# A change to a kernel

A Trainium2 kernel in raw Bass. Each change is traced through the code before it is run; then its result is given, and at the end why.

## The inputs

From the reference program:

~~~python
D_MODEL = 2048
BATCH = 1
SEQ = 256
DEPTH = 1
CHUNK = 64
HEAD_DIM = 128
SWA_Q_HEADS = 8
SWA_KV_HEADS = 2
WINDOW = 128
WINDOW_CHUNKS = WINDOW // CHUNK
SB_HEADS = 8
SB_BLOCK = 128
DN_HEADS = 8
DN_CONV = 4
SWA_Q_W = SWA_Q_HEADS * HEAD_DIM
SWA_KV_W = SWA_KV_HEADS * HEAD_DIM
SB_W = SB_HEADS * HEAD_DIM
DN_W = DN_HEADS * HEAD_DIM
IN_WIDTHS = (SWA_Q_W, SWA_KV_W, SWA_KV_W,
             SB_W, SB_W, SB_W,
             3 * DN_W, DN_HEADS, DN_HEADS, DN_W,
             D_MODEL, D_MODEL, D_MODEL)
N_IN = sum(IN_WIDTHS)
N_GROUPS = 4
EXPERTS_PER_GROUP = 8
N_EXPERTS = N_GROUPS * EXPERTS_PER_GROUP
TOP_K = 2
D_EXPERT = 512
MOE_BLOCK = 128
PLE_DIM = 256
kernel_name = "hybrid_swa_stickbreak_gdn_hiermoe"
~~~

The reference program's inputs, by name, type and shape:

~~~text
x: float32 [1, 256, 2048]
p: float32 [1, 1, 256, 256]
mix_norm: float32 [1, 2048]
w_in: float32 [1, 2048, 14864]
swa_q_norm: float32 [1, 128]
swa_k_norm: float32 [1, 128]
swa_sinks: float32 [1, 8]
sb_q_norm: float32 [1, 128]
sb_k_norm: float32 [1, 128]
dn_conv: float32 [1, 4, 3072]
dn_a_log: float32 [1, 8]
dn_dt_bias: float32 [1, 8]
dn_out_norm: float32 [1, 128]
w_branch_a: float32 [1, 1024, 2048]
w_branch_b: float32 [1, 1024, 2048]
w_branch_c: float32 [1, 1024, 2048]
w_out: float32 [1, 2048, 2048]
ffn_norm: float32 [1, 2048]
w_group: float32 [1, 2048, 4]
b_group: float32 [1, 4]
w_router: float32 [1, 2048, 32]
b_router: float32 [1, 32]
w_e_gate: float32 [1, 32, 2048, 512]
w_e_up: float32 [1, 32, 2048, 512]
w_e_down: float32 [1, 32, 512, 2048]
ple_norm: float32 [1, 2048]
w_ple_gate: float32 [1, 2048, 2048]
w_ple_proj: float32 [1, 256, 2048]
~~~

## The kernel

This version passes the check below. Parts that the changes do not touch are left out, as marked.

~~~python
import concourse.bass as bass
from concourse import mybir
from contextlib import ExitStack
F32 = mybir.dt.float32
F32R = mybir.dt.float32r
I32 = mybir.dt.int32
ALU = mybir.AluOpType
ACT = mybir.ActivationFunctionType
AX = mybir.AxisListType
ds = bass.ds
P = 128
D = 2048
KT = D // P
S = 256
TT = S // P
CH = 64
NCH = S // CH
NH = 8
# ... lines 19 to 21 left out
GATE = 8720
N_IN = GATE + 3 * D
NE, NG, EPG = 32, 4, 8
# ... lines 25 to 28 left out
HS = P ** -0.5
EPS = 1e-6
BIG = 1e30
F_NGC, F_BETA, F_BEG, F_KD, F_SINK, F_EGL, F_CONV = 0, 2, 4, 6, 8, 9, 13
NF = 25
# ... lines 34 to 39 stand in the diff
    ctx = ExitStack()
    with ctx:
        def sb(name, shape, dt=F32):
            return ctx.enter_context(nc.sbuf_tensor(name, shape, dt))
        sems = {}
        base = {name: (group, i) for group, names in (
            ("pool_step", ("iota", "ident", "consts")),
            ("pe_step", ("rows_bc", "abT", "ab_tok", "ksw_ss", "vT", "gc", "logits", "counts", "slots", "pT_mm")),
            ("act_step", ("x_rms", "abT_sb", "ksw_sq", "ksw_rt", "v_raw", "vt_sw", "ab_sp", "gc_exp", "egl", "x1_rms", "gexps",
                          "x3_rms")),
            ("dve_step", ("eps", "rb", "kT_sw", "ab_v", "g", "gc_sb", "maxes", "chosen", "windows", "jobs", "sel",
# ... lines 51 to 64 stand in the diff
                sems[name] = ctx.enter_context(nc.semaphore(name))
            return sems[name]
        def event(name, n):
            name, before = base.get(name, (name, 0))
            return sem(name), n + before
        ring_at = -(-nc.sbuf_base // 32) * 32
        ring = sb("ring", [P, 24576])
        x_tok_at = -(-nc.sbuf_base // 32) * 32
        x_tok = sb("x_tok", [P, TT, D])
        xnT_at = -(-nc.sbuf_base // 32) * 32
        xnT = sb("xnT", [P, KT, S])
        mo_at = -(-nc.sbuf_base // 32) * 32
# ... lines 77 to 83 stand in the diff
        nBb = hp[:, 2048:4096].rearrange("p (h s) -> p h s", h=NH)
        slot = [ring[:, 2048 * s:2048 * s + 2048].rearrange("p (t n) -> p t n", t=KT) for s in range(8)]
        arenas = [[ring, 16384, 24576], [mo, 0, 4096]]
        def tmp(n):
            for a in arenas:
# ... lines 89 to 94 left out
        za, sp, am, smx, pT = (tmp(384) for _ in range(5))
# ... lines 96 to 107 left out
        sm = sb("sm", [P, 16])
        head = sb("head", [P, NF, NH])
# ... lines 110 to 117 left out
        ident, ones, nones, negL, upper, capdn, nmask, cumc, sufc = (
            sb(n, [P, P]) for n in ("ident", "ones", "nones", "negL", "upper", "capdn", "nmask", "cumc", "sufc"))
# ... lines 120 to 133 left out
        tail = mo[:, KT * (NSLOT + WIN):10240]
# ... lines 135 to 138 left out
        ysb = raw_dn[:, :, :].rearrange("p a b -> p (a b)")[:, 0:512]
        pple = xnT[:, :, :].rearrange("p t s -> p (t s)").rearrange("p (t n) -> p t n", t=TT)
        h_tok = hp[:, :].rearrange("p (t k c) -> p t k c", t=TT, k=KT)
        x_n = hp[:, :].rearrange("p (t n) -> p t n", t=TT)
# ... lines 143 to 149 stand in the diff
        wl = [nc.alloc_sbuf_tensor_at(f"wl{p}", [P, KT, P], F32R, offset=ring_at + 8192 * p) for p in range(PAIRS)]
        h_hi = nc.alloc_sbuf_tensor_at("h_hi", [P, TT, KT, P], F32R, offset=xnT_at)
        h_lo = nc.alloc_sbuf_tensor_at("h_lo", [P, TT, KT, P], F32R, offset=hp_at)
        sel = nc.alloc_sbuf_tensor_at("sel", [P, TT, NSLOT], F32R, offset=mo_at + 4 * KT * (NSLOT + WIN))
        x3h = nc.alloc_sbuf_tensor_at("x3h", [P, KT, S], F32R, offset=mo_at + 4 * 4096)
        x3l = nc.alloc_sbuf_tensor_at("x3l", [P, KT, S], F32R, offset=hp_at)
# ... lines 156 to 169 stand in the diff
        bank = [ctx.enter_context(nc.psum_tensor(f"bank{i}", [P, 512], F32)) for i in range(8)]
        ab_psum = bank[6][:, 64:96].rearrange("p (t n) -> p t n", t=TT)
        w_in_v = w_in.rearrange("a (t p) n -> p (a t) n", p=P)
        w_br_v = [w.rearrange("a (t p) n -> p (a t) n", p=P) for w in (w_branch_a, w_branch_b, w_branch_c)]
        w_out_v = w_out.rearrange("a (t p) n -> p (a t) n", p=P)
# ... lines 175 to 185 left out
        def _(sp):
            sp.dma_start(x_tok[:], x.rearrange("a (t p) n -> p (a t) n", p=P)).then_inc(sem("x_in"), 16)
            sp.dma_start(ng[:], mix_norm.rearrange("a (t p) -> p (a t)", p=P)).then_inc(sem("ng_in"), 16)
            for s, c in enumerate((SWK, SWK + P)):
                sp.dma_start(slot[s], w_in_v[:, :, c:c + P]).then_inc(sem(f"full{s}"), 16)
            small = [(abw[:], w_in_v[:, :, DNAB:DNAB + 16]),
# ... lines 192 to 203 left out
            for i, (to, of) in enumerate(small):
                sp.dma_start(to, of).then_inc(sem("small_in"), 16)
            assert len(small) == SMALL
            for s, c in enumerate((SWV, SWV + P)):
                sp.dma_start(slot[2 + s], w_in_v[:, :, c:c + P]).then_inc(sem(f"full{2 + s}"), 16)
            for s in range(8):
                sp.wait_ge(*event("tile_mm", s + 1))
                sp.dma_start(slot[s % PAIRS], w_in_v[:, :, ds(tile_cols(s, 0), P)]).then_inc(sem(f"full{s % PAIRS}"), 16)
            with sp.Fori(1, NH) as h:
                for s in range(8):
# ... lines 214 to 249 stand in the diff
                sp.dma_start(pin[:, j, :], p.rearrange("l a (t p) n -> p (l a t) n", p=P)[:, j, :]).then_inc(sem("p_in"), 16)
            sp.dma_start(wpp[:], wpp_v).then_inc(sem("p_in"), 16)
            with sp.Fori(1, NE) as e:
                for i in range(6):
# ... lines 254 to 261 left out
            for j in range(NPL):
                for t in range(TT):
                    sp.wait_ge(*event("result", 2 * j + t + 1))
                    sp.dma_start(out_v[:, t, j * PN:j * PN + PN], x_tok[:, t, j * PN:j * PN + PN])\
# ... lines 266 to 268 left out
        def _(pool):
            sel_ = pool.affine_select
            pool.iota(ioi, pattern=[[1, NSLOT + WIN]], base=0, channel_multiplier=0)
            pool.memset(ident[:], 0.0)
# ... lines 273 to 277 left out
            pool.drain()
            pool.tensor_copy(iota[:], ioi).then_inc(sem("iota"), 1)
            sel_(out=ident[:], in_=ident[:], compare_op=ALU.not_equal, fill=1.0, base=0, pattern=[[-1, P]],
                 channel_multiplier=1).then_inc(sem("ident"), 1)
            sel_(out=negL[:], in_=nones[:], compare_op=ALU.is_ge, fill=0.0, base=0, pattern=[[-1, P]], channel_multiplier=1)
            sel_(out=upper[:], in_=ones[:], compare_op=ALU.is_gt, fill=0.0, base=0, pattern=[[1, P]], channel_multiplier=-1)
            for b in (0, 2):
                sel_(out=capsb[:, b, :], in_=capsb[:, b, :], compare_op=ALU.is_gt, fill=-BIG, base=0,
                     pattern=[[1, P]], channel_multiplier=-1)
            sel_(out=capdn[:], in_=capdn[:], compare_op=ALU.is_ge, fill=-BIG, base=0, pattern=[[1, P]], channel_multiplier=-1)
            sel_(out=nmask[:], in_=nones[:], compare_op=ALU.is_gt, fill=0.0, base=0, pattern=[[1, P]], channel_multiplier=-1)
            sel_(out=cumc[:], in_=ones[:], compare_op=ALU.is_ge, fill=0.0, base=0, pattern=[[1, P]], channel_multiplier=-1)
            sel_(out=sufc[:], in_=ones[:], compare_op=ALU.is_gt, fill=0.0, base=0, pattern=[[-1, P]], channel_multiplier=1)
            pool.drain()
# ... lines 292 to 294 left out
            pool.drain()
            pool.memset(sufc[CH:P, 0:CH], 0.0)
            pool.memset(masksw[CH:P, 1, CH:P], -BIG)
            pool.drain()
            pool.memset(masksw[0:CH, 0, CH:P], -BIG)
            pool.memset(masksw[0:CH, 2, CH:P], -BIG)
            pool.drain()
            pool.memset(masksw[:, 1, 0:CH], -BIG)
            pool.tensor_scalar(desc[:, 0:NG], iota[:, 0:NG], -1.0, float(NG), ALU.mult, ALU.add)
            pool.tensor_scalar(desc[:, NG:NG + NE], iota[:, 0:NE], -1.0, float(NE), ALU.mult, ALU.add)
            pool.tensor_scalar(thr[:], iota[0:NE, 0:8], float(WIN), float(WIN), ALU.mult, ALU.add)
            pool.drain().then_inc(sem("consts"), 1)
            def lo(p, t):
                pool.wait_ge(*event("w_hi", t + 1))
                pool.tensor_tensor(wl[p][:], slot[p], wh[p][:], ALU.subtract).then_inc(sem("w_lo"), 1)
            lo(0, 0)
            for i in range(8):
                t, k = i // 4, 4 * (i % 4)
                pool.wait_ge(*event("x_hi", i + 1))
                pool.tensor_tensor(xl[:, k:k + 4, t * P:t * P + P], xnT[:, k:k + 4, t * P:t * P + P],
                                   xh[:, k:k + 4, t * P:t * P + P], ALU.subtract).then_inc(sem("x_lo"), 1)
            lo(1, 1)
            pool.wait_ge(*event("small_in", 16 * SMALL))
            pool.tensor_copy(abh[:], abw)
            pool.drain()
            pool.tensor_tensor(abl[:], abw, abh[:], ALU.subtract).then_inc(sem("ab_parts"), 1)
            lo(2, 2)
            lo(3, 3)
            for s in range(8):
                lo(s % PAIRS, PRO + s)
# ... lines 325 to 336 stand in the diff
                    .then_inc(sem("h_lo"), 1)
            def ple_lo(j):
                pool.wait_ge(*event("p_hi", j + 1))
                pool.tensor_tensor(pll[j % 4][:], pl_slot[j % 4], plh[j % 2][:], ALU.subtract).then_inc(sem("p_lo"), 1)
            ple_lo(0)
            ple_lo(1)
            for i in range(8):
                t, k = i // 4, 4 * (i % 4)
                pool.wait_ge(*event("x3_hi", i + 1))
                pool.tensor_tensor(x3l[:, k:k + 4, t * P:t * P + P], x3T[:, k:k + 4, t * P:t * P + P],
                                   x3h[:, k:k + 4, t * P:t * P + P], ALU.subtract).then_inc(sem("x3_lo"), 1)
# ... lines 348 to 350 left out
        def _(pe):
            mm = pe.matmul
            pe.wait_ge(*event("ident", 1))
            def transposes(src, ready, evac, base):
                for i in range(8):
                    t, k = i // 4, 4 * (i % 4)
                    if i % 4 == 0:
                        pe.wait_ge(*event(ready, base // 4 + t + 1))
                    if i >= 4:
                        pe.wait_ge(*event(evac, base + i - 3))
                    for j in range(4):
                        m = pe.transpose(bank[2 + i % 4][:, j * P:j * P + P], src(t, k + j), ident[:])
                    m.then_inc(sem(evac + "_in"), 1)
            transposes(lambda t, k: x_n[:, t, k * P:k * P + P], "x_n", "xnT", 0)
            def tile(to, p, t, part=0, parts=1):
                steps = [(wh[p], x_, k) for k in range(KT) for x_ in (xh, xl)] + [(wl[p], xh, k) for k in range(KT)]
                n = len(steps) // parts
                if part == 0:
                    pe.wait_ge(*event("w_hi", t + 1))
                for i in range(part * n, part * n + n):
                    w_, x_, k = steps[i]
                    if i == 2 * KT:
                        pe.wait_ge(*event("w_lo", t + 1))
                    m = mm(to, w_[:, k, :], x_[:, k, :], start=(i == 0), stop=(i == len(steps) - 1))
                return m
            pe.wait_ge(*event("x_lo", 8))
            for g in range(2):
                tile(bank[0][:, g * S:g * S + S], g, g).then_inc(sem("tile_mm"), 1)
# ... lines 379 to 382 left out
            for i, (w_, x_) in enumerate(((abh, xh), (abh, xl), (abl, xh))):
                for k in range(KT):
                    m = mm(bank[7][0:16, 0:S], w_[:, k, :], x_[:, k, :], start=(i + k == 0), stop=(i == 2 and k == KT - 1))
# ... lines 386 to 391 left out
            for g in range(2):
                tile(bank[1][:, g * S:g * S + S], 2 + g, 2 + g).then_inc(sem("tile_mm"), 1)
# ... lines 394 to 408 left out
            def dense(h, q):
                s = q // 4
                if q % 4 == 0 and not (isinstance(h, int) and 8 * h + s < 2):
                    pe.wait_ge(*event("raw", 8 * h + s - 1))
                m = tile(bank[s % 2][:, 0:S], s % PAIRS, 8 * h + s + PRO, q % 4, 4)
                if q % 4 == 3:
                    m.then_inc(sem("tile_mm"), 1)
            def mix(m, n, dense):
# ... lines 417 to 505 left out
                for c in range(NCH):
                    t, r0 = c // 2, CH * (c % 2)
                    r = slice(r0, r0 + CH)
                    cc = slice(c * CH, c * CH + CH)
# ... lines 510 to 530 left out
                pe.wait_ge(*event("dn_osq", n))
                mm(bank[2][:, 0:S], ones[:], sq_dn[:, 0:S], start=True, stop=True).then_inc(sem("dn_oss"), 1)
            pe.wait_ge(*event("kT_sw", 1))
            pe.wait_ge(*event("v_raw", 1))
            for q in range(32):
# ... lines 536 to 578 stand in the diff
                for k in range(KT):
                    m = mm(bank[6][:, t * 36:t * 36 + 36], xnT[:, k, t * P:t * P + P], wr[:, k, :],
                           start=(k == 0), stop=(k == KT - 1))
            m.then_inc(sem("logits"), 1)
            pe.wait_ge(*event("chosen", 1))
# ... lines 584 to 595 left out
            mm(bank[2][:, 64:96], nwb, ident[0:NE, 0:NE], start=True, stop=True).then_inc(sem("slots"), 1)
# ... lines 597 to 612 left out
            def window(v, full, last):
                pe.wait_ge(*event("xw", v))
                pe.wait_ge(*event("hidden", v))
                for i, b in ((0, 0), (1, 0), (2, 1), (3, 1)):
                    pe.wait_ge(*event(f"mfull{i}", full))
                    for k in range(8):
                        for j in range(4):
# ... lines 620 to 622 left out
                            if last and i == 2 and k == 0 and j == 0:
# ... lines 624 to 637 left out
                pe.transpose(bank[2][:, S:S + P], hh, ident[:]).then_inc(sem("hT_mm"), 1)
                pe.wait_ge(*event("hidT", v))
                for i in range(2):
                    pe.wait_ge(*event(f"mfull{4 + i}", full))
# ... lines 642 to 650 left out
            def expert(e, e1):
                more = pe.value_load(jobs[0:1, 0, ds(e, 1)], min_val=0, max_val=7)
# ... lines 653 to 660 left out
            more = pe.value_load(jobs[0:1, 0, NE - 1:NE], min_val=0, max_val=7)
            w0 = pe.value_load(jobs[0:1, 1, NE - 1:NE], min_val=0, max_val=64)
            for t in range(TT):
                combine(w0 + more + 2, t).then_inc(sem("c_mm"), 1)
# ... lines 665 to 680 left out
            for i in range(NPL * TT):
                j, t = i // TT, i % TT
                b, rows_ = bank[4 + (i + 2) % 4][:, 0:PN], slice(t * P, t * P + P)
                if t == 0:
                    pe.wait_ge(*event("p_hi", j + 1))
# ... lines 686 to 691 left out
                if t == 0:
                    pe.wait_ge(*event("p_lo", j + 1))
# ... lines 694 to 703 left out
        def _(act):
            def f(out, in_, func, **kw):
                return act.activation(out, in_, func, **kw)
            def load_exp_ln():
                act.add_instruction(mybir.InstLoadActFuncSet(act_func_set_id=EXP_LN_SET, name=nc.get_next_instruction_name(),
                                                             engine=mybir.EngineType.Activation))
            def inverse_root(to, of, scale):
                f(to, of, ACT.Ln, scale=scale, bias=epsb[:, 0:1])
                act.drain()
                return f(to, to, ACT.Exp, scale=-0.5)
            load_exp_ln()
            def mean_squares(ready):
                for t in range(TT):
                    f(dump, x_tok[:, t, :], ACT.Square, accum_out=rs2[:, t:t + 1])
                    act.drain()
                inverse_root(rs2[:, 4:6], rs2[:, 0:2], 1.0 / D).then_inc(sem(ready), 1)
            act.wait_ge(*event("x_in", 16))
            act.wait_ge(*event("eps", 1))
            mean_squares("x_rms")
            def hi(h, s):
                p, before = s % PAIRS, 0 if isinstance(h, int) and h < 0 else 1 + 2 * h + s // PAIRS
                act.wait_ge(*event(f"full{p}", 16 * (before + 1)))
                f(wh[p][:], slot[p], ACT.Copy).then_inc(sem("w_hi"), 1)
            hi(-1, 0)
            hi(-1, 1)
            for i in range(8):
                t, k = i // 4, 4 * (i % 4)
                act.wait_ge(*event("xnT", i + 1))
                f(xh[:, k:k + 4, t * P:t * P + P], xnT[:, k:k + 4, t * P:t * P + P], ACT.Copy).then_inc(sem("x_hi"), 1)
# ... lines 733 to 735 left out
            f(abT[0:16, :], bank[7][0:16, 0:S], ACT.Copy).then_inc(sem("abT_sb"), 1)
            act.wait_ge(*event("tile_mm", 2))
            f(sq_sb, bank[0][:], ACT.Square).then_inc(sem("ksw_sq"), 1)
# ... lines 739 to 742 left out
            act.wait_ge(*event("tile_mm", 4))
            f(sq_dn, bank[1][:], ACT.Copy).then_inc(sem("v_raw"), 1)
            act.wait_ge(*event("vT", 1))
            f(vt_sw, bank[3][:].rearrange("p (g n) -> p g n", g=2), ACT.Copy).then_inc(sem("vt_sw"), 1)
# ... lines 747 to 750 left out
            act.drain()
            f(gt[:, 1, :], gt[:, 1, :], ACT.Exp, scale=-1.0)
            act.drain()
# ... lines 754 to 758 left out
            for i in range(0, 8, 2):
# ... lines 760 to 762 left out
                act.drain().then_inc(sem("Gb"), 1)
            f(head[:, F_EGL:F_EGL + 4, :], Gb.rearrange("p h (c s) -> p c h s", c=NCH)[:, :, :, CH - 1], ACT.Exp)\
                .then_inc(sem("egl"), 1)
            def evacuate(s, h):
                to = (raw_dn[:, 0, 3:], raw_dn[:, 1, 3:], raw_dn[:, 2, 3:], raw_v, raw_sb[:, 0, :], raw_sb[:, 1, :],
                      raw_z, raw_sw)[s]
                act.wait_ge(*event("tile_mm", 8 * h + s + PRO + 1))
                f(to, bank[s % 2][:, 0:S], ACT.Copy).then_inc(sem("raw"), 1)
            def mix(n, evac, hi, sigmoid_conv):
                act.drain()
                f(sq_sb, raw_sb[:, :, :].rearrange("p a s -> p (a s)"), ACT.Square).then_inc(sem("sb_sq"), 1)
                act.wait_ge(*event("dn_silu", n))
                f(sq_dn, cv[:, 0:2 * S], ACT.Square).then_inc(sem("dn_sq"), 1)
                f(sq_sw, raw_sw, ACT.Square).then_inc(sem("sw_sq"), 1)
# ... lines 777 to 780 left out
                act.wait_ge(*event("head", n))
# ... lines 782 to 787 left out
                f(v_sb, bank[5][:, 0:S].rearrange("p (t n) -> p t n", t=TT), ACT.Copy).then_inc(sem("sb_v"), 1)
# ... lines 789 to 792 left out
                act.drain()
                f(za, za, ACT.Exp, scale=-1.0)
                act.drain()
# ... lines 796 to 798 left out
                f(eG, Gb[:, ds(n - 1, 1), :].rearrange("p a s -> p (a s)"), ACT.Exp).then_inc(sem("dn_eg"), 1)
# ... lines 800 to 810 left out
                f(smx[:, P:3 * P], smx[:, P:3 * P], ACT.Exp, bias=sm[:, 3:4], accum_out=sm[:, 5:6])
                f(sm[:, 6:8], sm[:, 2:4], ACT.Exp, bias=hs[:, F_SINK:F_SINK + 1]).then_inc(sem("sw_exp"), 1)
# ... lines 813 to 816 left out
                f(pm, bank[7][:, 0:S], ACT.Copy).then_inc(sem("dn_roundp"), 1)
                act.wait_ge(*event("sw_prT", n))
                f(pT, bank[4][:, 0:384], ACT.Copy).then_inc(sem("sw_pT"), 1)
                hi(5)
                for r in range(5):
                    act.wait_ge(*event("dn_sqr", 6 * n - 5 + r))
                    f(pm, bank[7][:, 0:S], ACT.Copy).then_inc(sem("dn_roundp"), 1)
                    if r == 0:
                        act.wait_ge(*event("sw_av", n))
                        f(outs[:, 0, ds(n - 1, 1), :].rearrange("p a s -> p (a s)"), bank[5][:, 0:S], ACT.Copy)\
                            .then_inc(sem("sw_out"), 1)
                    if r == 3:
                        hi(6)
                    if r == 4:
                        f(ez, raw_z, ACT.Sigmoid).then_inc(sem("z_sig"), 1)
                        sigmoid_conv()
                    if r == 2:
                        evac(3)
                        act.wait_ge(*event("sb_av", n))
                        f(outs[:, 1, ds(n - 1, 1), :].rearrange("p a s -> p (a s)"), bank[5][:, S:2 * S], ACT.Copy)\
                            .then_inc(sem("sb_out"), 1)
                act.wait_ge(*event("dn_w", n))
                f(nwT, bank[7][:, 0:S], ACT.Copy, scale=-1.0).then_inc(sem("dn_nw"), 1)
                evac(4)
                hi(7)
                evac(5)
                hi(8)
# ... lines 844 to 846 left out
                f(sq_dn[:, 0:S], bank[4][:, 0:S], ACT.Square).then_inc(sem("dn_osq"), 1)
                hi(9)
# ... lines 849 to 851 left out
            def conv_sig(n):
                act.wait_ge(*event("dn_conv", n))
                f(ex, cv, ACT.Sigmoid).then_inc(sem("dn_sig"), 1)
            for s in range(8):
                hi(0, s + 2)
                evacuate(s, 0)
                if s == 5:
# ... lines 859 to 887 stand in the diff
            inverse_root(rs2[:, 4:6], rs2[:, 0:2], 1.0 / D).then_inc(sem("x1_rms"), 1)
            act.wait_ge(*event("logits", 1))
            for t in range(TT):
                f(h_hi[:, t, :, :], h_tok[:, t, :, :], ACT.Copy).then_inc(sem("h_hi"), 1)
            act.wait_ge(*event("maxes", 1))
            f(rsm[:, 8, :], rsm[:, 7, :], ACT.Exp)
            for t in range(TT):
                f(lg[:, t, 0:NG], lg[:, t, 0:NG], ACT.Exp, bias=rsm[:, 6, t:t + 1], accum_out=rsm[:, 9, t:t + 1])
            act.drain().then_inc(sem("gexps"), 1)
            for k in range(1, KT, 2):
                act.wait_ge(*event("gather_mm", k + 1))
                act.wait_ge(*event("gathered", k))
                f(xs[:, k, 0:NSLOT], bank[2 + k % 4][:], ACT.Copy, scale=ngf[:, k:k + 1]).then_inc(sem("gathered"), 1)
            def window(v):
                act.wait_ge(*event("gate_mm", v))
                f(eg, bank[0][:, 0:P], ACT.Sigmoid).then_inc(sem("gate_sig"), 1)
                act.wait_ge(*event("swT_mm", v))
                f(swT, bank[2][:, 0:S].rearrange("p (t n) -> p t n", t=TT), ACT.Copy).then_inc(sem("swT"), 1)
                act.wait_ge(*event("hT_mm", v))
                f(hT, bank[2][:, S:S + P], ACT.Copy).then_inc(sem("hidT"), 1)
                act.wait_ge(*event("y_mm", v))
                f(ysb, bank[3][:], ACT.Copy).then_inc(sem("y"), 1)
            act.wait_ge(*event("jobs", 1))
            with act.Fori(0, NE) as e:
                more = act.value_load(jobs[0:1, 0, ds(e, 1)], min_val=0, max_val=7)
                w0 = act.value_load(jobs[0:1, 1, ds(e, 1)], min_val=0, max_val=64)
                with act.Fori(0, more + 1) as w:
                    window(w0 + w + 1)
                act.drain().then_inc(sem("mused5"), 1)
            def ple_hi(j):
                act.wait_ge(*event(f"plfull{j % 4}", 16 * (j // 4 + 1)))
                f(plh[j % 2][:], pl_slot[j % 4], ACT.Copy).then_inc(sem("p_hi"), 1)
            ple_hi(0)
            ple_hi(1)
            load_exp_ln()
            act.wait_ge(*event("x2_all", 1))
            mean_squares("x3_rms")
            for i in range(8):
                t, k = i // 4, 4 * (i % 4)
                act.wait_ge(*event("x3T", i + 1))
                f(x3h[:, k:k + 4, t * P:t * P + P], x3T[:, k:k + 4, t * P:t * P + P], ACT.Copy).then_inc(sem("x3_hi"), 1)
            for i in range(NPL * TT):
# ... lines 930 to 933 left out
                f(pe_e[i % 2], bank[4 + (i + 2) % 4][:, 0:PN], ACT.Sigmoid).then_inc(sem("ple_sig"), 1)
# ... lines 935 to 937 left out
        def _(dve):
            tt, ts, stt = dve.tensor_tensor, dve.tensor_scalar, dve.scalar_tensor_tensor
            def nxt():
                dve.drain()
# ... lines 942 to 951 left out
            for t in range(TT):
                ts(x_n[:, t, :], x_tok[:, t, :], rs2[:, 4 + t:5 + t], None, ALU.mult).then_inc(sem("x_n"), 1)
# ... lines 954 to 971 left out
            tt(g_(0), ab_psum[:, :, 0:8], bc(rb[:, 0:8].unsqueeze(1), [P, TT, 8]), ALU.add).then_inc(sem("ab_v"), 1)
# ... lines 973 to 994 left out
            for i in range(8):
# ... lines 996 to 998 left out
                if i >= 1:
                    j = i - 1
                    if j % 2 == 0:
                        dve.wait_ge(*event("Gb", j // 2 + 1))
                        dve.engine_nop().then_inc(sem("diag_bc"), 1)
# ... lines 1004 to 1010 left out
            dve.drain().then_inc(sem("head"), 1)
            def tap(j, n):
                if j == 0:
                    dve.wait_ge(*event("raw", 8 * n - 5))
# ... lines 1015 to 1027 left out
            def mix(n, next_tap, next_silu):
                one = ds(n - 1, 1)
                dve.drain()
# ... lines 1031 to 1058 left out
                ts(sm[:, 2:4], sm[:, 0:2], hs[:, F_SINK:F_SINK + 1], -1.0, ALU.max, ALU.mult).then_inc(sem("sw_max"), 1)
# ... lines 1060 to 1067 left out
                dve.tensor_copy(p4[:, :, 1, :], bc(ident[:].unsqueeze(1), [P, TT, P])).then_inc(sem("dn_round"), 1)
                dve.wait_ge(*event("dn_eg", n))
                tt(eG, eG, qk_dn[:, 0:S], ALU.mult).then_inc(sem("decays_used"), 1)
# ... lines 1071 to 1073 left out
                tt(sm[:, 8:10], sm[:, 4:6], sm[:, 6:8], ALU.add)
                nxt()
                dve.reciprocal(sm[:, 10:12], sm[:, 8:10])
                nxt()
                ts(smx[:, 0:P], smx[:, 0:P], sm[:, 10:11], None, ALU.mult)
                ts(smx[:, P:3 * P], smx[:, P:3 * P], sm[:, 11:12], None, ALU.mult).then_inc(sem("sw_pr"), 1)
                for r in range(6):
# ... lines 1081 to 1084 left out
                    i = tt(p4[:, :, 1, :], b6[:, :, 1, :], p4[:, :, 1, :], ALU.add)
# ... lines 1086 to 1091 left out
                for c in range(NCH):
                    t, r = c // 2, slice(CH * (c % 2), CH * (c % 2) + CH)
                    dve.wait_ge(*event("dn_v", 4 * n - 3 + c))
                    dve.tensor_copy(vn[r, t * P:t * P + P], bank[6][r, t * P:t * P + P]).then_inc(sem("dn_vn"), 1)
                    if c < NCH - 1:
# ... lines 1097 to 1099 left out
                        else:
                            i = stt(state, state, hs[:, F_EGL + c:F_EGL + c + 1], bank[7][:, S:S + P], ALU.mult, ALU.add)
# ... lines 1102 to 1105 left out
                stt(outs[:, 2, one, :].rearrange("p a s -> p (a s)"), bank[4][:, 0:S], gains[:, 4:5], r_dn[:, 0:S],
                    ALU.mult, ALU.mult).then_inc(sem("head"), 1)
            for j in range(4):
                tap(j, 1)
            silu(1)
# ... lines 1111 to 1137 stand in the diff
                   ALU.mult).then_inc(sem("h_tok"), 1)
            evac_T(xnT, "hT", ngf)
            dve.wait_ge(*event("logits", 1))
            R = lambda i: rsm[:, i, :]
            b8 = lambda i, w: bc(rsm[:, i, :].unsqueeze(2), [P, TT, w])
            lp = bank[6][:, 0:72].rearrange("p (t n) -> p t n", t=TT)
            tt(lg[:], lp, bc(rb[:, 24:60].unsqueeze(1), [P, TT, 36]), ALU.add)
# ... lines 1145 to 1158 left out
            ts(gm, g4, 1.0, BIG, ALU.subtract, ALU.mult)
# ... lines 1160 to 1165 left out
            for t in range(TT):
                e4 = el[:, t, :].rearrange("p (g e) -> p g e", g=NG)
                tt(e4, e4, bc(gm[:, t, :].unsqueeze(2), [P, NG, EPG]), ALU.add)
            nxt()
            def first_max(m, first, one_hot, scratch):
# ... lines 1171 to 1176 left out
                dve.tensor_reduce(R(first), scratch, AX.X, ALU.max)
                nxt()
                tt(one_hot, bc(desc[:, NG:].unsqueeze(1), [P, TT, NE]), b8(first, NE), ALU.is_equal)
# ... lines 1180 to 1182 left out
            stt(el, oh1, -3e38, el, ALU.mult, ALU.add)
            nxt()
            first_max(4, 5, oh2, rt[:, 5])
            tt(R(7), R(4), R(2), ALU.subtract).then_inc(sem("maxes"), 1)
            O = rt[:, 6]
            tt(O, oh1, oh2, ALU.add).then_inc(sem("chosen"), 1)
# ... lines 1189 to 1195 left out
            ts(nwb, bc(thr[:, 0:1], [NE, P]), 1.0, None, ALU.add).then_inc(sem("windows"), 1)
# ... lines 1197 to 1214 left out
            ts(jobs[0:1, 0, :], bank[2][0:1, 64:96], 1.0, None, ALU.subtract).then_inc(sem("jobs"), 1)
# ... lines 1216 to 1240 left out
            dve.drain().then_inc(sem("y"), 1)
            dve.engine_nop().then_inc(sem("hidden"), 1)
            dve.engine_nop().then_inc(sem("x2"), 1)
            def add(v, t):
# ... lines 1245 to 1249 left out
            def window(v, c):
                dve.tensor_copy(xw, xs[:, :, ds(c, WIN)]).then_inc(sem("xw"), 1)
# ... lines 1252 to 1262 left out
            with dve.Fori(0, NE) as e:
                more = dve.value_load(jobs[0:1, 0, ds(e, 1)], min_val=0, max_val=7)
# ... lines 1265 to 1272 left out
            more = dve.value_load(jobs[0:1, 0, NE - 1:NE], min_val=0, max_val=7)
# ... lines 1274 to 1276 left out
            dve.drain().then_inc(sem("x2_all"), 1)
# ... lines 1278 to 1286 left out
            for t in range(TT):
                ts(x3n[:, t, :], x_tok[:, t, :], rs2[:, 4 + t:5 + t], None, ALU.mult).then_inc(sem("x3n"), 1)
# ... lines 1289 to 1291 left out
            for i in range(NPL * TT):
# ... lines 1293 to 1297 left out
                tt(x_tok[:, t, c], x_tok[:, t, c], pe_e[i % 2], ALU.add).then_inc(sem("result"), 1)
# ... lines 1299 to 1316 left out
~~~

## The check

Each version is built for the chip and then run in the instruction-level simulator with its race detector on. The run must end, and the outputs must be finite and agree with the reference within bounds. A version can fail by a data race, a semaphore race, a deadlock, NaN or inf, wrong values, a read of memory that it has not written, or a refusal by the build. The simulator fills memory that was never written with NaN and refuses most reads of bytes that still belong to an earlier tile. The race detector takes semaphore waits and drains, with what follows from them, as order. Queue order serves between TensorE's matmuls and transposes, except in the row-tile case below; on another engine it does not order a compute instruction's write after an earlier compute instruction's read, whatever the distance. It also counts as data races, when nothing orders them, two engines on one PSUM bank and 32-partition quadrant, reads included; two matmuls from different row tiles of one tiling mode into one bank and quadrant; and two Pool instructions in which different Q7 cores both read or both write the same 16 partitions, the cores being counted from each operand's start partition. A wait on an engine's compute instruction covers its earlier compute instructions. Most reads of SBUF or PSUM bytes last written under another tensor's name are refused, padding included.

## Change 1, to the kernel above

~~~diff
--- before.py
+++ after.py
@@ -34,6 +34,14 @@
 SMALL = 19
 EXP_LN_SET = 6
 PAIRS, PRO = 4, 4
+NG_U, NU, POOL_UNITS = 72, 88, 8
+def gate_units(i):
+    return range(4) if i == 0 else range(6 * i - 2, 6 * i + 2)
+def branch_units(i):
+    return range(6 * i + 8, 6 * i + 10) if i < 11 else range(70, 72)
+def out_units(n):
+    return range(NG_U + 4 * n, NG_U + 4 * n + 4)
+TRANSPOSE_AT = (26, 44, 62, 73)
 def hybrid_trunk(nc, x, p, mix_norm, w_in, swa_q_norm, swa_k_norm, swa_sinks, sb_q_norm, sb_k_norm, dn_conv,
                  dn_a_log, dn_dt_bias, dn_out_norm, w_branch_a, w_branch_b, w_branch_c, w_out, ffn_norm, w_group,
                  b_group, w_router, b_router, w_e_gate, w_e_up, w_e_down, ple_norm, w_ple_gate, w_ple_proj, out):
@@ -51,14 +59,13 @@
                           "x2_all", "pT"))) for i, name in enumerate(names)}
         base.update(h_tok=("x_n", 2), x3n=("x_n", 4), hT=("xnT", 8), hT_in=("xnT_in", 8), x3T=("xnT", 16),
                     x3T_in=("xnT_in", 16))
-        for b in range(3):
-            base[f"gfull{b}"] = (f"full{b}", 16 * (1 + 2 * NH))
-        base["g_hi"], base["g_lo"] = ("w_hi", PRO + 8 * NH), ("w_lo", PRO + 8 * NH)
+        for b in range(PAIRS):
+            base[f"ufull{b}"] = (f"full{b}", 16 * (1 + 2 * NH))
+        base["u_hi"], base["u_lo_pool"] = ("w_hi", PRO + 8 * NH), ("w_lo", PRO + 8 * NH)
         for b in range(4):
             base[f"plfull{b}"] = (f"mfull{b}", 16 * NE)
         base["x3_hi"], base["x3_lo"] = ("x_hi", 8), ("x_lo", 8)
-        base["p_hi"], base["p_lo"] = ("w_hi", PRO + 8 * NH + 3 * KT), ("w_lo", PRO + 8 * NH + 3 * KT)
-        base["wofull2"], base["wofull3"] = ("full0", 16 * (1 + 2 * NH + KT)), ("wofull0", 16)
+        base["p_hi"], base["p_lo"] = ("w_hi", PRO + 8 * NH + NU), ("w_lo", PRO + 8 * NH + POOL_UNITS)
         def sem(name):
             name = base.get(name, (name, 0))[0]
             if name not in sems:
@@ -77,7 +84,6 @@
         mo = sb("mo", [P, 10240])
         hp_at = -(-nc.sbuf_base // 32) * 32
         hp = sb("hp", [P, 4096])
-        merged = mo[:, 0:4096].rearrange("p (f s) -> p f s", f=KT)
         outs = mo[:, 4096:10240].rearrange("p (b h s) -> p b h s", b=3, h=NH)
         xs = mo[:, 0:KT * (NSLOT + WIN)].rearrange("p (t s) -> p t s", t=KT)
         Gb = hp[:, 0:2048].rearrange("p (h s) -> p h s", h=NH)
@@ -143,7 +149,7 @@
         x3T = hp[:, :].rearrange("p (t s) -> p t s", t=KT)
         x3n = mo[:, 0:4096].rearrange("p (t n) -> p t n", t=TT)
         dump = mo[:, 4096:6144]
-        br_slot = [hp[:, 1024 * b:1024 * b + 1024].rearrange("p (t n) -> p t n", t=8) for b in range(3)]
+        unit_slot = [ring[:, 2048 * i:2048 * i + 2048].rearrange("p (t n) -> p t n", t=4) for i in range(PAIRS)]
         xh = nc.alloc_sbuf_tensor_at("xh", [P, KT, S], F32R, offset=x_tok_at)
         xl = nc.alloc_sbuf_tensor_at("xl", [P, KT, S], F32R, offset=xnT_at)
         wh = [nc.alloc_sbuf_tensor_at(f"wh{p}", [P, KT, P], F32R, offset=ring_at + 8192 * (PAIRS + p)) for p in range(PAIRS)]
@@ -156,14 +162,18 @@
         plh = [nc.alloc_sbuf_tensor_at(f"plh{i}", [P, KT, 256], F32R, offset=ring_at + 16384 * (4 + i)) for i in range(2)]
         pll = [nc.alloc_sbuf_tensor_at(f"pll{i}", [P, KT, 256], F32R, offset=ring_at + 16384 * i) for i in range(4)]
         abh, abl = (nc.alloc_sbuf_tensor_at(n, [P, KT, 16], F32R, offset=mo_at + 4 * o) for n, o in (("abh", 8192), ("abl", 8448)))
-        wo_slot = [ring[:, c:c + 8192].rearrange("p (t n) -> p t n", t=KT) for c in (16384, 8192, 0, 16384)]
+        uh, ul = ([w[:].rearrange("p t n -> p (t n)").rearrange("p (k n) -> p k n", k=4) for w in ws] for ws in (wh, wl))
+        oh = nc.alloc_sbuf_tensor_at("oh", [P, 3, NH, S], F32R, offset=ring_at + 4 * 16384)
+        ol = nc.alloc_sbuf_tensor_at("ol", [P, 3, NH, S], F32R, offset=mo_at + 4 * 4096)
+        mh = nc.alloc_sbuf_tensor_at("mh", [P, KT, S], F32R, offset=mo_at)
+        ml = nc.alloc_sbuf_tensor_at("ml", [P, KT, S], F32R, offset=hp_at)
+        esig = [ring[:, 22528 + 512 * t:23040 + 512 * t] for t in range(TT)]
+        macc = [ring[:, 23552 + 512 * t:24064 + 512 * t] for t in range(TT)]
         m_flat = [ring[:, 4096 * i:4096 * i + 4096].rearrange("p (a n) -> p a n", a=1) for i in range(6)]
         m_gu = [ring[:, 4096 * i:4096 * i + 4096].rearrange("p (t n) -> p t n", t=8) for i in range(4)]
         m_down = [ring[:, 4096 * i:4096 * i + 4096].rearrange("p (a t n) -> p a t n", a=1, t=2) for i in (4, 5)]
         PN, NPL = 256, D // 256
         pl_slot = [ring[:, 4096 * i:4096 * i + 4096].rearrange("p (t n) -> p t n", t=KT) for i in range(4)]
-        esig = [ring[:, 14336 + 256 * b:14592 + 256 * b] for b in range(3)]
-        macc = ring[:, 15104:15360]
         pe_e = [mo[:, 8192 + 256 * i:8448 + 256 * i] for i in range(2)]
         wpp = hp[:, :].rearrange("p (t n) -> p t n", t=2)
         pin = raw_sb
@@ -214,36 +224,40 @@
                     sp.wait_ge(*event("tile_mm", 8 * h + s + 1))
                     sp.dma_start(slot[s % PAIRS], w_in_v[:, :, ds(tile_cols(s, 1) + (h - 1) * P, P)])\
                         .then_inc(sem(f"full{s % PAIRS}"), 16)
-            for b in range(3):
-                sp.wait_ge(*event("tile_mm", 8 * NH + b + 1))
-                sp.dma_start(slot[b], w_in_v[:, :, GATE + b * D:GATE + b * D + P]).then_inc(sem(f"gfull{b}"), 16)
-            sp.wait_ge(*event("decays_used", NH))
-            for b in range(3):
-                sp.dma_start(br_slot[b], w_br_v[b][:, :, 0:P]).then_inc(sem(f"bfull{b}"), 16)
-            sp.wait_ge(*event("head", NH + 1))
-            sp.dma_start(wo_slot[0], w_out_v[:, :, 0:512]).then_inc(sem("wofull0"), 16)
-            with sp.Fori(1, KT) as f:
-                for b in range(3):
-                    sp.wait_ge(*event(f"gused{b}", f))
-                    sp.dma_start(slot[b], w_in_v[:, :, ds(GATE + b * D + f * P, P)]).then_inc(sem(f"gfull{b}"), 16)
-                    sp.wait_ge(*event(f"bused{b}", f))
-                    sp.dma_start(br_slot[b], w_br_v[b][:, :, ds(P + (f - 1) * P, P)]).then_inc(sem(f"bfull{b}"), 16)
+            def unit_load(u):
+                if u < PAIRS:
+                    sp.wait_ge(*event("tile_mm", 8 * NH + u + 1))
+                else:
+                    sp.wait_ge(*event("unit_mm", u - PAIRS + 1))
+                if u >= NG_U:
+                    n, k = (u - NG_U) // 4, 4 * ((u - NG_U) % 4)
+                    of = w_out_v[:, k:k + 4, 512 * n:512 * n + 512]
+                else:
+                    for i in range(12):
+                        n, b = i // 3, i % 3
+                        if u in gate_units(i):
+                            k = 4 * (u - gate_units(i)[0])
+                            of = w_in_v[:, k:k + 4, GATE + b * D + 512 * n:GATE + b * D + 512 * n + 512]
+                        if u in branch_units(i):
+                            k = 4 * (u - branch_units(i)[0])
+                            of = w_br_v[b][:, k:k + 4, 512 * n:512 * n + 512]
+                sp.dma_start(unit_slot[u % PAIRS], of).then_inc(sem(f"ufull{u % PAIRS}"), 16)
+            for u in range(NU):
+                unit_load(u)
+                if u == 74:
+                    sp.wait_ge(*event("unit_mm", gate_units(11)[3] + 1))
+                    sp.dma_start(x_tok[:], x.rearrange("a (t p) n -> p (a t) n", p=P)).then_inc(sem("x_in"), 16)
             def expert_piece(i, e):
                 if i < 2:
                     return sp.dma_start(m_flat[i], weg_v[:, ds(e, 1), i * 4096:i * 4096 + 4096])
                 if i < 4:
                     return sp.dma_start(m_flat[i], weu_v[:, ds(e, 1), (i - 2) * 4096:(i - 2) * 4096 + 4096])
                 return sp.dma_start(m_down[i - 4], wed_v[:, ds(e, 1), 2 * (i - 4):2 * (i - 4) + 2, :])
-            for b in range(3):
-                sp.wait_ge(*event(f"gused{b}", KT))
-            sp.wait_ge(*event("merged", KT))
-            sp.dma_start(wo_slot[1], w_out_v[:, :, 512:1024]).then_inc(sem("wofull1"), 16)
-            sp.dma_start(x_tok[:], x.rearrange("a (t p) n -> p (a t) n", p=P)).then_inc(sem("x_in"), 16)
-            sp.dma_start(wo_slot[2], w_out_v[:, :, 1024:1536]).then_inc(sem("wofull2"), 16)
-            sp.wait_ge(*event("wo_mm", 2))
-            sp.dma_start(wo_slot[3], w_out_v[:, :, 1536:2048]).then_inc(sem("wofull3"), 16)
-            for i in (2, 3, 0, 1, 4, 5):
-                sp.wait_ge(*event("wo_mm", (6, 4, 8)[i // 2]))
+            for i in (4, 5, 0, 2, 1, 3):
+                if i == 4:
+                    sp.wait_ge(*event("mT_lo", 8))
+                elif i < 4:
+                    sp.wait_ge(*event("unit_mm", NU - 2 + 2 * (i % 2)))
                 expert_piece(i, 0).then_inc(sem(f"mfull{i}"), 16)
             sp.wait_ge(*event("gathered", KT))
             for j in range(TT):
@@ -325,12 +339,10 @@
             with pool.Fori(1, NH) as h:
                 for s in range(8):
                     lo(s % PAIRS, 8 * h + s + PRO)
-            def gates_lo(f):
-                for b in range(3):
-                    lo(b, 3 * f + b + PRO + 8 * NH)
-            gates_lo(0)
-            with pool.Fori(1, KT) as f:
-                gates_lo(f)
+            for u in range(POOL_UNITS):
+                pool.wait_ge(*event("u_hi", u + 1))
+                pool.tensor_tensor(ul[u % PAIRS], unit_slot[u % PAIRS], uh[u % PAIRS], ALU.subtract)\
+                    .then_inc(sem("u_lo_pool"), 1)
             for t in range(TT):
                 pool.wait_ge(*event("h_hi", t + 1))
                 pool.tensor_tensor(h_lo[:, t, :, :], h_tok[:, t, :, :], h_hi[:, t, :, :], ALU.subtract)\
@@ -536,43 +548,72 @@
                 dense(0, q)
             with pe.Fori(1, NH) as h:
                 mix(h - 1, h, lambda q: dense(h, q))
+            def unit(u, to, hi, lo, k0, first, last, part=0, parts=1):
+                p = u % PAIRS
+                steps = [(x_, w_, t, k) for x_, w_ in ((hi, uh), (lo, uh), (hi, ul)) for t in range(TT) for k in range(4)]
+                n = len(steps) // parts
+                if part == 0:
+                    pe.wait_ge(*event("u_hi", u + 1))
+                for j in range(part * n, part * n + n):
+                    x_, w_, t, k = steps[j]
+                    if j == 16 and u < POOL_UNITS:
+                        pe.wait_ge(*event("u_lo_pool", u + 1))
+                    elif j == 16:
+                        pe.wait_ge(*event("u_lo", u - POOL_UNITS + 1))
+                    m = mm(to[t][:], x_(k0 + k, t), w_[p][:, k, :], start=(first and j < 8 and k == 0),
+                           stop=(last and j >= 16 and k == 3))
+                if part == parts - 1:
+                    m.then_inc(sem("unit_mm"), 1)
+            tok = lambda t: slice(t * P, t * P + P)
+            def gate_unit(i, j, part=0, parts=1):
+                unit(gate_units(i)[j], bank[2 * (i % 2):2 * (i % 2) + 2], lambda k, t: xh[:, k, tok(t)],
+                     lambda k, t: xl[:, k, tok(t)], 4 * j, j == 0, j == 3, part, parts)
             def first_gates(q):
-                if 12 <= q < 28 and q % 2 == 0:
-                    b, part = (q - 12) // 8, (q - 12) // 2 % 4
-                    if part == 0:
-                        pe.wait_ge(*event("raw", 8 * NH + b - 1))
-                    m = tile(bank[b][:, 0:S], b, PRO + 8 * NH + b, part, 4)
-                    if part == 3:
-                        m.then_inc(sem(f"gused{b}"), 1)
+                if q == 0:
+                    pe.wait_ge(*event("raw", 8 * NH))
+                gate_unit(0, q // 8, q % 8, 8)
             mix(NH - 1, NH, first_gates)
             pe.wait_ge(*event("head", NH + 1))
-            def gates(f, first):
-                for b in range(3):
-                    if not first:
-                        pe.wait_ge(*event(f"gsig{b}", f))
-                    if not first or b == 2:
-                        tile(bank[b][:, 0:S], b, 3 * f + b + PRO + 8 * NH).then_inc(sem(f"gused{b}"), 1)
-                    pe.wait_ge(*event(f"bfull{b}", (f + 1) * 16))
-                    if not first:
-                        pe.wait_ge(*event("merged", f))
-                    for k in range(8):
-                        m = mm(bank[3 + b][:, 0:S], br_slot[b][:, k, :], outs[:, b, k, :], start=(k == 0), stop=(k == 7))
-                    m.then_inc(sem(f"bused{b}"), 1)
-            gates(0, True)
-            with pe.Fori(1, KT) as f:
-                gates(f, False)
-            pe.wait_ge(*event("merged", KT))
+            def gate(i):
+                if i >= 2:
+                    pe.wait_ge(*event("gsig", 2 * i - 2))
+                for j in range(4):
+                    gate_unit(i, j)
+            def branch(i):
+                b = i % 3
+                if i >= 1:
+                    pe.wait_ge(*event("prod", 2 * i))
+                if i < 3:
+                    pe.wait_ge(*event("o_hi", b + 1))
+                    pe.wait_ge(*event("o_lo", b + 1))
+                for j in range(2):
+                    unit(branch_units(i)[j], bank[4:6], lambda k, t: oh[:, b, k, tok(t)],
+                         lambda k, t: ol[:, b, k, tok(t)], 4 * j, j == 0, j == 1)
+            def merged_transposes(n):
+                for t in range(TT):
+                    pe.wait_ge(*event("merged", 2 * n + t + 1))
+                    if n:
+                        pe.wait_ge(*event("mT_lo", 2 * n - 1 + t))
+                    for j in range(4):
+                        m = pe.transpose(bank[6 + t][:, j * P:j * P + P], macc[t][:, j * P:j * P + P], ident[:])
+                    m.then_inc(sem("mT_in"), 1)
+            for i in range(12):
+                if i < 11:
+                    gate(i + 1)
+                if i in (3, 6, 9):
+                    merged_transposes(i // 3 - 1)
+                branch(i)
             for n in range(4):
-                for t in range(TT):
-                    i = 2 * n + t
-                    if t == 0:
-                        pe.wait_ge(*event(f"wofull{n}", 16))
-                    if i >= 2:
-                        pe.wait_ge(*event("x1", i - 1))
-                    for k in range(KT):
-                        m = mm(bank[6 + t][:], merged[:, k, t * P:t * P + P], wo_slot[n][:, k, :],
-                               start=(k == 0), stop=(k == KT - 1))
-                    m.then_inc(sem("wo_mm"), 1)
+                pe.wait_ge(*event("gsig", 22 + 2 * n if n < 2 else 24))
+                if n >= 2:
+                    pe.wait_ge(*event("x1", 2 * n - 2))
+                for j in range(4):
+                    if n == 0:
+                        pe.wait_ge(*event("mT_lo", 2 * j + 2))
+                    unit(out_units(n)[j], bank[2 * (n % 2):2 * (n % 2) + 2], lambda k, t: mh[:, k, tok(t)],
+                         lambda k, t: ml[:, k, tok(t)], 4 * j, j == 0, j == 3)
+                    if n == 0 and j == 0:
+                        merged_transposes(3)
             transposes(lambda t, k: h_tok[:, t, k, :], "h_tok", "hT", 0)
             pe.wait_ge(*event("hT", 8))
             for t in range(TT):
@@ -859,29 +900,46 @@
                     conv_sig(1)
             with act.Fori(1, NH) as h:
                 mix(h, lambda s: evacuate(s, h), lambda s: hi(h, s), lambda: conv_sig(h + 1))
-            mix(NH, lambda s: None, lambda s: hi(NH, s) if s == 2 else None, lambda: None)
-            def gate_hi(b, t):
-                act.wait_ge(*event(f"gfull{b}", 16 * (t + 1)))
-                f(wh[b][:], slot[b], ACT.Copy).then_inc(sem("g_hi"), 1)
-            def gates(f1, more):
-                for b in range(3):
-                    act.wait_ge(*event(f"gused{b}", f1))
-                    f(esig[b], bank[b][:, 0:S], ACT.Sigmoid).then_inc(sem(f"gsig{b}"), 1)
-                    if more:
-                        gate_hi(b, f1)
-            gates(1, True)
-            with act.Fori(2, KT) as f1:
-                act.wait_ge(*event("merged", f1 - 1))
-                gates(f1, True)
-            act.wait_ge(*event("merged", KT - 1))
-            gates(KT, False)
-            load_exp_ln()
-            for i in range(8):
-                n, t = i // 2, i % 2
-                act.wait_ge(*event("x1", i + 1))
-                f(dump[:, n * 512:n * 512 + 512], x_tok[:, t, n * 512:n * 512 + 512], ACT.Square,
-                  accum_out=sm[:, 4 * t + n:4 * t + n + 1])
-                act.drain()
+            def unit_hi(u):
+                act.wait_ge(*event(f"ufull{u % PAIRS}", 16 * (u // PAIRS + 1)))
+                f(uh[u % PAIRS], unit_slot[u % PAIRS], ACT.Copy).then_inc(sem("u_hi"), 1)
+            def first_units(s):
+                if s in (2, 3, 5, 6, 7, 8):
+                    unit_hi(s if s < 4 else s - 1)
+            mix(NH, lambda s: None, first_units, lambda: None)
+            def sig(i):
+                act.wait_ge(*event("unit_mm", gate_units(i)[3] + 1))
+                if i:
+                    act.wait_ge(*event("prod", 2 * i))
+                for t in range(TT):
+                    f(esig[t], bank[2 * (i % 2) + t][:], ACT.Sigmoid).then_inc(sem("gsig"), 1)
+            def merged_hi(n):
+                for t in range(TT):
+                    act.wait_ge(*event("mT_in", 2 * n + t + 1))
+                    f(mh[:, 4 * n:4 * n + 4, t * P:t * P + P], bank[6 + t][:].rearrange("p (k n) -> p k n", k=4), ACT.Copy)\
+                        .then_inc(sem("mT_hi"), 1)
+            def x1_squares(n):
+                for t in range(TT):
+                    act.wait_ge(*event("x1", 2 * n + t + 1))
+                    f(dump[:, n * 512:n * 512 + 512], x_tok[:, t, n * 512:n * 512 + 512], ACT.Square,
+                      accum_out=sm[:, 4 * t + n:4 * t + n + 1])
+                    act.drain()
+            act.wait_ge(*event("head", NH + 1))
+            for b in range(3):
+                f(oh[:, b, :, :], outs[:, b, :, :], ACT.Copy).then_inc(sem("o_hi"), 1)
+            sig(0)
+            for u in range(8, NU):
+                if u % 6 == 5 and u // 6 < 12 and u > 5:
+                    sig(u // 6)
+                if u - 3 in TRANSPOSE_AT:
+                    merged_hi(TRANSPOSE_AT.index(u - 3))
+                if u == 80:
+                    load_exp_ln()
+                if u in (83, 87):
+                    x1_squares((u - 83) // 4)
+                unit_hi(u)
+            x1_squares(2)
+            x1_squares(3)
             for t in range(TT):
                 f(sm[:, 8 + 4 * t:12 + 4 * t], sm[:, 4 * t:4 * t + 4], ACT.Copy, accum_out=rs2[:, t:t + 1])
             act.drain()
@@ -1111,27 +1169,48 @@
             with dve.Fori(1, NH) as h:
                 mix(h, lambda j: tap(j, h + 1), lambda: silu(h + 1))
             mix(NH, lambda j: None, lambda: None)
-            def gates(f1, at_):
-                for b in range(3):
-                    dve.wait_ge(*event(f"gsig{b}", f1))
-                    dve.wait_ge(*event(f"bused{b}", f1))
-                    i = tt(esig[b], esig[b], bank[3 + b][:, 0:S], ALU.mult)
-                    if b:
-                        nxt()
-                        to = macc if b == 1 else merged[:, at_, :].rearrange("p a s -> p (a s)")
-                        i = tt(to, esig[b], esig[0] if b == 1 else macc, ALU.add)
-                i.then_inc(sem("merged"), 1)
-            dve.wait_ge(*event("head", NH + 1))
-            gates(1, ds(0, 1))
-            with dve.Fori(2, KT + 1) as f1:
-                gates(f1, ds(f1 - 1, 1))
-            for i in range(8):
-                n, t = i // 2, i % 2
-                dve.wait_ge(*event("wo_mm", i + 1))
-                o = x_tok[:, t, n * 512:n * 512 + 512]
-                if i == 0:
-                    dve.wait_ge(*event("x_in", 32))
-                tt(o, o, bank[6 + t][:], ALU.add).then_inc(sem("x1"), 1)
+            def unit_lo(u):
+                dve.wait_ge(*event("u_hi", u + 1))
+                tt(ul[u % PAIRS], unit_slot[u % PAIRS], uh[u % PAIRS], ALU.subtract).then_inc(sem("u_lo"), 1)
+            def prod(i):
+                b = i % 3
+                dve.wait_ge(*event("gsig", 2 * i + 2))
+                dve.wait_ge(*event("unit_mm", branch_units(i)[1] + 1))
+                if i >= 3 and b == 0:
+                    dve.wait_ge(*event("mT_in", 2 * (i // 3)))
+                for t in range(TT):
+                    tt(macc[t] if b == 0 else esig[t], esig[t], bank[4 + t][:], ALU.mult).then_inc(sem("prod"), 1)
+                if b:
+                    nxt()
+                    for t in range(TT):
+                        m = tt(macc[t], macc[t], esig[t], ALU.add)
+                        if b == 2:
+                            m.then_inc(sem("merged"), 1)
+            def merged_lo(n):
+                for t in range(TT):
+                    dve.wait_ge(*event("mT_hi", 2 * n + t + 1))
+                    tt(ml[:, 4 * n:4 * n + 4, t * P:t * P + P], bank[6 + t][:].rearrange("p (k n) -> p k n", k=4),
+                       mh[:, 4 * n:4 * n + 4, t * P:t * P + P], ALU.subtract).then_inc(sem("mT_lo"), 1)
+            def x1_add(n):
+                dve.wait_ge(*event("unit_mm", out_units(n)[3] + 1))
+                dve.wait_ge(*event("x_in", 32))
+                for t in range(TT):
+                    o = x_tok[:, t, n * 512:n * 512 + 512]
+                    tt(o, o, bank[2 * (n % 2) + t][:], ALU.add).then_inc(sem("x1"), 1)
+            for b in range(3):
+                dve.wait_ge(*event("o_hi", b + 1))
+                tt(ol[:, b, :, :], outs[:, b, :, :], oh[:, b, :, :], ALU.subtract).then_inc(sem("o_lo"), 1)
+            for u in range(POOL_UNITS, NU):
+                if u % 6 == 1 and u >= 13 and (u - 13) // 6 < 11:
+                    prod((u - 13) // 6)
+                if u == 75:
+                    prod(11)
+                if u - 3 in TRANSPOSE_AT:
+                    merged_lo(TRANSPOSE_AT.index(u - 3))
+                if u in (79, 83, 87):
+                    x1_add((u - 79) // 4)
+                unit_lo(u)
+            x1_add(3)
             dve.wait_ge(*event("x1_rms", 1))
             for t in range(TT):
                 ts(h_tok[:, t, :, :], x_tok[:, t, :].rearrange("p (c k) -> p k c", k=KT), rs2[:, 4 + t:5 + t], None,
~~~

### Trace

1. The hunks in order.
   - Constants: NU=88 units, POOL_UNITS=8, helpers, TRANSPOSE_AT.
   - Semaphore bases: `ufull` starts at full 272, `u_hi` and `u_lo_pool` at 68, `p_hi` at 68+88, `p_lo` at 68+8.
   - Views: `merged`, `br_slot` and `wo_slot` go. `unit_slot`, `uh`/`ul`, `oh`, `ol`, `mh`, `ml`, `esig` and `macc` come.
   - SP: unit loads, the x_tok reload, expert piece order.
   - Pool: low parts of units 0..7.
   - PE: gate units (banks 0-3), branch units (4-5), merged transposes (6-7), output units (0-3).
   - ACT: `unit_hi`, `sig`, `merged_hi`, `x1_squares`.
   - DVE: `ol`, `unit_lo`, `prod`, `merged_lo`, `x1_add`.

2. Space in ring. `oh` covers elements 16384..22528 (3·8·256 = 6144). `esig` covers 22528..23552 and `macc` 23552..24576, ending exactly at ring's 24576. `unit_slot` is 0..8192, and `uh` is 8192..16384 on `wh`. These do not overlap, except that `ul` lies on `unit_slot`, a subtract in place at equal addresses.

3. Names. `oh` and `ol` are written before PE waits `o_hi` and `o_lo`. `mh` and `ml` are written before PE waits `mT_lo`. `wh`/`wl` keep their tensor names through the rearranged view. The subtracts read PSUM only in `merged_lo`, on DVE with one PSUM input, which is legal. Nothing is read unwritten here.

4. Unit numbering. Gate 0 has units 0..3, gate 1 has 4..7, branch 0 has 8,9, gate 2 has 10..13, branch 1 has 14,15, gate 11 has 64..67, branch 10 has 68,69 and branch 11 has 70,71. PE's order gate(i+1), branch(i) takes them ascending, so `unit_mm` = u+1 after unit u.

5. Do the counts of `w_hi` agree with base 68? The last loop trip's hi(7,8) gives before = 1+14+2 = 17 and waits full0 ≥ 288 = `ufull0` 16. It is therefore unit 0's copy, and hi(7,9) is unit 1's. `first_units` adds units 2..7. After mix(NH), `w_hi` is 68+8 = 76, so `u_hi` is 8. The counts agree.

6. Can `first_units` stall the last mix? Unit 4 at hi(5) needs `unit_mm` 1, PE's q=7. Unit 5 at hi(6) needs q=15, which the normal trip's evac(3) already needed before it. Unit 6 at hi(7) needs q=23, as the normal evac(5) right after it does. Unit 7 at hi(8) needs q=31. The PE lines with the last q calls and ACT lines 844-846 are left out, so this stays open; PE shows no q call after its `dn_osq` wait.

7. PE starts and stops. A unit has 24 steps; `first and j < 8 and k == 0` starts each of its two banks once. With parts=8, j=16 falls in part 5, where the Pool wait stands. Gate 0 fills all of banks 0 and 1. `dense` already clears and writes those banks all through mix, and `raw` 64 covers their ACT reads.

8. After mix(NH), ACT waits `head` NH+1, makes `oh` (`o_hi` 1..3) and runs sig(0): `unit_mm` ≥ 4, `gsig` = 2. DVE makes `ol`, `o_lo` = 3. PE runs gate(1), units 4..7, with hi copies and Pool low parts in hand, so `unit_mm` = 8.

9. Next the ACT loop `for u in range(8, NU)`. For u=8, 9, 10 only `unit_hi(u)` runs. Their loads wait `unit_mm` 5, 6, 7, all reached. `u_hi` becomes 11 (`w_hi` 79). At u=11, 11 % 6 == 5, so `sig(1)` comes before `unit_hi(11)`.

10. sig(1) waits `unit_mm` ≥ gate_units(1)[3]+1 = 8, met. Then `if i: act.wait_ge(*event("prod", 2 * i))` waits `prod` ≥ 2. This guards `esig`, which is single-buffered and is read by prod(0). Where does `prod` reach 2?

11. `prod` is incremented only inside `prod(i)` on DVE. The loop calls it under `u % 6 == 1 and u >= 13`, so prod(0) stands at u=13, after `unit_lo(8)` to `unit_lo(12)`.

12. The DVE loop by hand: u=8, 9, 10 wait `u_hi` 9, 10, 11, all met. At u=11, `unit_lo(11)` waits `dve.wait_ge(*event("u_hi", u + 1))`, that is `u_hi` ≥ 12 (`w_hi` 80). The twelfth copy is ACT's `unit_hi(11)`, which is behind sig(1) on ACT's in-order stream. unit_lo(12) would need `u_hi` ≥ 13 too.

13. Could another engine break the ring? ACT is at `prod` ≥ 2 with `u_hi` = 11. DVE is at `u_hi` ≥ 12 with `prod` = 0. PE finishes branch(0), units 8 and 9 (`u_lo` 1, 2), and then unit 10 of gate 2 (`gsig` 2 is met). It stops at unit 11 for `u_hi` 12, at `unit_mm` = 11. Pool has finished its eight units and waits for `h_hi`. SP can still load through unit 14, but increments only `ufull`. No one else increments `w_hi` or `prod`. The cycle is ACT → DVE → ACT, independent of timing.

14. Is a count off by one hiding a pass? With one extra `u_hi`, DVE would pass unit_lo(11) but still stop at unit_lo(12), two copies beyond `unit_hi(10)`. prod(0) needs both. The cycle stands.

15. Remaining places. gate(i) waits `gsig` 2i-2, the right count for the bank pair. branch(i) waits `prod` 2i for banks 4-5. Transposes reuse banks 6-7 after `mT_lo` 2n-1+t, correct for each t. The x_tok reload waits `unit_mm` 68, the end of gate 11, the last reader of `xh`. Expert pieces 4 and 5 wait `mT_lo` 8, after `oh`, `esig` and `macc` are used. Pieces 0 and 2 wait 86 and pieces 1 and 3 wait 88, matching slots 0-1 and 2-3.

16. Weighing. No race or value fault was found ahead of u=11, and the hi(8) question of step 6 could only be another stall. The certain fault is that sig(1) at ACT's u=11 needs prod(0), while DVE reaches prod(0) only after the copies of units 11 and 12 that ACT makes after sig(1). The forecast is that the run stops with ACT, DVE and PE waiting: a deadlock.

Verdict before the run: it deadlocks (chance of passing: 3 in 100).

### Result

The version deadlocked.

~~~text
DeadlockException: Deadlock detected!
simulate(): machine quiescent with 62 timeline(s) still parked — deadlock:
  core 0 I-228: parked on SemWait { wait: SyncWait { sync_type: semaphore, id: 108, ant_name: Some("unit_mm"), wait_mode: sem_ge_imm, wait_value: Some(12), wait_reg: None }, receive_overhead_ns: 0 }
  core 0 I-2378: parked on SemWait { wait: SyncWait { sync_type: semaphore, id: 128, ant_name: Some("w_hi"), wait_mode: sem_ge_imm, wait_value: Some(80), wait_reg: None }, receive_overhead_ns: 29 }
~~~

## Trying a fix

Steps 10 to 13 found it: `w_hi` 80 is 68 + 12, the copy of unit 11 held behind `sig(1)`; `unit_mm` 12 parks SP's unit 15 load. Moving `sig(i)` after unit 6i+6's copy frees `prod`. Separately, `prod` precedes the add reading `esig`; it must follow that read.

~~~diff
--- before.py
+++ after.py
@@ -592,5 +592,5 @@
             def merged_transposes(n):
                 for t in range(TT):
-                    pe.wait_ge(*event("merged", 2 * n + t + 1))
+                    pe.wait_ge(*event("prod", 6 * n + t + 5))
                     if n:
                         pe.wait_ge(*event("mT_lo", 2 * n - 1 + t))
@@ -930,6 +930,6 @@
             sig(0)
             for u in range(8, NU):
-                if u % 6 == 5 and u // 6 < 12 and u > 5:
-                    sig(u // 6)
+                if u % 6 == 1 and u < 79:
+                    sig(u // 6 - 1)
                 if u - 3 in TRANSPOSE_AT:
                     merged_hi(TRANSPOSE_AT.index(u - 3))
@@ -1180,11 +1180,11 @@
                     dve.wait_ge(*event("mT_in", 2 * (i // 3)))
                 for t in range(TT):
-                    tt(macc[t] if b == 0 else esig[t], esig[t], bank[4 + t][:], ALU.mult).then_inc(sem("prod"), 1)
+                    m = tt(macc[t] if b == 0 else esig[t], esig[t], bank[4 + t][:], ALU.mult)
+                    if b == 0:
+                        m.then_inc(sem("prod"), 1)
                 if b:
                     nxt()
                     for t in range(TT):
-                        m = tt(macc[t], macc[t], esig[t], ALU.add)
-                        if b == 2:
-                            m.then_inc(sem("merged"), 1)
+                        tt(macc[t], macc[t], esig[t], ALU.add).then_inc(sem("prod"), 1)
             def merged_lo(n):
                 for t in range(TT):
~~~

Before `sig(i)`, ACT now copies through unit 6i+6, all that DVE needs to reach `prod(i-1)`; `sig(11)` falls at u=73, ahead of `prod(11)` at 75. Each `prod(i)` still adds two, now after the last read of `esig`, so the PE waits hold, and 6n+5+t replaces `merged` exactly. The risks are a race or value fault in code never yet reached, or in left-out lines; the printed waits appear to cover the reuses. Chance of passing: 82 in 100.

The patched version passed the check.

The run confirms that the cycle is gone and that no race is reported with the `esig` wait in place; it was not run on a chip. The patch cures both faults. It orders slightly more than it must: where the preceding `prod` has `b` = 1, PE's branch units now wait for its adds too, although banks 4-5 are free after the products. The move of `sig` and the move of the `prod` increments were not tested apart, so the need for the second rests on the code.

## Why change 1 failed

The rule comes from the code: a wait must not precede, on its own queue, an increment that the awaited event needs. Before the change, Pool made the low parts of the gate tiles, so no product stood on DVE's queue behind a low part that had to wait for an ACT copy.

The second rule is that a buffer's release must follow its last read. Before the change, `esig` had one tile per branch, and ACT waited `merged`, incremented by the last add, before it wrote them again.

A chip would hang too: the Trainium skill's PSUM page calls the ScalarE and VectorE queues strict FIFO, and semaphores alone join the engines (not run).

The trace in hindsight. The forecast was right. Steps 10 to 13 decided it, and step 13's "stops at unit 11" and "load through unit 14" fit both printed waits. Step 6 left a stall in the last mix open because of left-out lines. The result closes it: a wait for `unit_mm` 12 is reached on SP only after eleven units are done. The trace missed a later hazard. `prod` counted only the products, so from `sig(2)` on, at each `sig(i)` where `prod(i - 1)` has `b` nonzero, the adds `tt(macc[t], macc[t], esig[t], ALU.add)` could still be reading `esig`. The patched version puts the increment on those adds; no run shows the cycle cured with that hazard left in.

To carry over. When other work is interleaved with a stream of unit copies, list each engine's program order by unit number and check that the event each wait awaits needs nothing placed after that wait on the same queue.
